# A change to a kernel

A Trainium2 kernel in Tile. Each change is traced through the code before it is run; then its result is given, and at the end why.

## The inputs

From the reference program:

~~~python
D_MODEL = 1024
BATCH = 1
SEQ = 1024
DEPTH = 1
RET_HEADS = 4
RET_DK = 256
RET_DV = 512
RET_CHUNK = 128
RET_QK_W = RET_HEADS * RET_DK
RET_V_W = RET_HEADS * RET_DV
ATT_GROUPS = ((128, 1), (512, 4), (2048, 16))
N_ATT_GROUPS = len(ATT_GROUPS)
ATT_HEADS_PER_GROUP = 4
ATT_HEAD_DIM = 128
ATT_GROUP_W = ATT_HEADS_PER_GROUP * ATT_HEAD_DIM
N_ATT_HEADS = N_ATT_GROUPS * ATT_HEADS_PER_GROUP
REL_BUCKETS = 32
REL_MAX_DIST = 2048
D_FF = 4 * D_MODEL
N_BRANCHES = 2
RMS_EPS = 1e-6
GN_EPS = 1e-5
ROPE_BASE = 10000.0
IN_SIZES = ([RET_QK_W, RET_QK_W, RET_V_W, RET_V_W]
            + [ATT_GROUP_W] * (3 * N_ATT_GROUPS)
            + [D_MODEL] * N_BRANCHES)
IN_COLS = sum(IN_SIZES)
IN_OFFSETS = [sum(IN_SIZES[:i + 1]) for i in range(len(IN_SIZES) - 1)]
kernel_name = "hybrid_retention_dilated_attn_block"
_drawn_inputs = setup_inputs
def setup_inputs(seed: int = 0) -> dict:
    key = jax.random.key(seed)
    ks = jax.random.split(key, 18)
    nrm = jax.random.normal
    f32 = jnp.float32
    return {
        "x": nrm(ks[0], (BATCH, SEQ, D_MODEL), f32),
        "c": nrm(ks[1], (BATCH, D_MODEL), f32),
        "w_ada": nrm(ks[2], (DEPTH, D_MODEL, 6 * D_MODEL), f32) * D_MODEL ** -0.5,
        "b_ada": nrm(ks[3], (DEPTH, 6 * D_MODEL), f32) * 0.02,
        "norm1_g": 1.0 + 0.02 * nrm(ks[4], (DEPTH, D_MODEL), f32),
        "w_in": nrm(ks[5], (DEPTH, D_MODEL, IN_COLS), f32) * D_MODEL ** -0.5,
        "rel_bias": nrm(ks[6], (REL_BUCKETS, N_ATT_HEADS), f32) * 0.5,
        "ret_gn_g": 1.0 + 0.02 * nrm(ks[7], (DEPTH, RET_V_W), f32),
        "ret_gn_b": 0.02 * nrm(ks[8], (DEPTH, RET_V_W), f32),
        "w_ret_out": nrm(ks[9], (DEPTH, RET_V_W, D_MODEL), f32) * RET_V_W ** -0.5,
        "w_att_out": nrm(ks[10], (DEPTH, ATT_GROUP_W, D_MODEL), f32) * ATT_GROUP_W ** -0.5,
        "w_o": nrm(ks[11], (DEPTH, D_MODEL, D_MODEL), f32) * D_MODEL ** -0.5,
        "norm2_g": 1.0 + 0.02 * nrm(ks[12], (DEPTH, D_MODEL), f32),
        "w_ff1": nrm(ks[13], (DEPTH, D_MODEL, D_FF), f32) * D_MODEL ** -0.5,
        "w_ff2": nrm(ks[14], (DEPTH, D_FF, D_MODEL), f32) * D_FF ** -0.5,
        "norm_f_g": 1.0 + 0.02 * nrm(ks[15], (D_MODEL,), f32),
    }
def setup_inputs(seed=0):
    import zlib
    import numpy as np
    out = dict(_drawn_inputs(seed))
    spreads = {}
    factors = {'norm1_g': 5.291,
     'ret_gn_g': 21.418,
     'ret_gn_b': 21.525,
     'norm2_g': 13.749,
     'norm_f_g': 21.063,
     'rel_bias': 14.762}
    for name, (base, spread) in spreads.items():
        noise = np.random.default_rng([zlib.crc32(name.encode()), seed]).standard_normal(out[name].shape)
        drawn = base * np.exp(spread * noise) if base else spread * noise
        out[name] = __import__('jax').numpy.asarray(drawn.astype(out[name].dtype))
    for name, factor in factors.items():
        out[name] = (out[name] * factor).astype(out[name].dtype)
    return out
~~~

## The kernel

This version passes the check below. Parts that the changes do not touch are left out, as marked.

~~~python
import itertools
import math
from contextlib import ExitStack
import numpy as np
import concourse.bass as bass
import concourse.tile as tile
from concourse import mybir
from concourse._compat import with_exitstack
F32 = mybir.dt.float32
F32R = mybir.dt.float32r
AF = mybir.ActivationFunctionType
ALU = mybir.AluOpType
# ... lines 13 to 111 left out
def block_kernel(ctx, tc, io, stop=None, dbg=None):
# ... lines 113 to 168 left out
    ORDER = ("11", "s1", "s3", "s2", "12", "22", "s4")
# ... lines 170 to 234 left out
        def run(self, items, sums, before=lambda q, n: None, after=lambda q, n: None, ahead=lambda q, n: False,
                rate=lambda q: 9, between=lambda q, n: None):
# ... lines 237 to 757 left out
    def u_place(i, part, j):
        name = f"uw{part}{i}{j}"
        return whl.tile([P, 1024], F32R, tag="w" + part, name=name) if i % 2 == 0 else x4(name, F32R)
    def u_block(i, blk, j):
        s, b = USEQ[i][0], ("11", "12", "21", "22").index(blk)
# ... lines 763 to 852 left out
    def more_values(ahead):
# ... lines 854 to 871 left out
        def pair_load(q):
            for part in (1, 2):
                a_load(q, part)
# ... lines 875 to 893 left out
        for i in range(len(USEQ)):
# ... lines 895 to 911 left out
            for p in range(4):
# ... lines 913 to 922 left out
                if i == last:
                    BA.prep((0, ORDER[p]))
# ... lines 925 to 955 left out
                t = x4(f"xa{name}{m}", F32R)
                XA[name, m] = t[:, :512], t[:, 512:]
            hi, lo = XA[name, m]
            nc.scalar.copy(hi, r)
            late_low(lambda lo=lo, r=r, hi=hi: nc.vector.tensor_sub(lo, r, fv(hi)))
    r_pairs = [("r", t, h) for h in range(H) for t in "qk"]
    a_pairs = [("a", g, p) for p in range(2) for g in range(3)]
    g_pairs = [("g", i) for i in range(len(GATES) // 2)]
    k_pairs = [("k", 2, p) for p in range(2)]
    s_pairs = [("s", i) for i in range(H * 3 // 4)]
    PAIRS = [{"r": r_pairs, "a": a_pairs, "g": g_pairs, "k": k_pairs, "s": s_pairs}[i].pop(0)
             for i in "rargrarkrargrarkgagasss"]
    MOD0 = 16 * len(ORDER) + 4
    NA = len(PAIRS)
    OA = {}
    def a_load(q, part):
        pair = PAIRS[q]
        src = io[{"g": "w_gate2", "a": "w_aq", "k": "w_ak2", "s": "w_rg2"}.get(pair[0]) or f"w_r{pair[1]}"]
        i = 2 * pair[1] + pair[2] if pair[0] == "a" else pair[-1]
        if q == 0 or q % 2 == 0 and part == 2:
            r = x4(f"wa{q}{part}")
        else:
            r = wraw.tile([P, 1024], F32, tag="raw", name=f"wa{q}{part}")
        nc.sync.dma_start(r, src[2 * i + part - 1])
        BA.raw[q, part] = r
    def a_place(kind, name):
        return x4(name, F32R) if kind == "x" else whl.tile([P, 1024], F32R, tag=kind, name=name)
    def a_two(name):
        t = x4(name)
        return t.rearrange("p (a b) -> p a b", a=2)
    pairs = {}
    def a_temps(name, i):
        if i == 0:
            pairs[name] = a_two(name)
        return pairs[name][:, i]
    def a_out(q, n, x, y=None):
        pair = PAIRS[q]
        if q not in OA:
            OA[q] = [x4(f"qa{q}{i}") for i in range(2)]
        i, t = int(n[0]) - 1, int(n[1]) - 1
        o, view = OA[q][i][:, 512 * t:512 * t + 512], lambda z: z
        if pair[0] in "ak" and pair[1] == 1:
            o = OA[q][i].rearrange("p (r n i) -> p r n i", r=4, n=2)[:, :, t, :]
            view = lambda z: z.rearrange("p (i r) -> p r i", r=4)
        elif pair[0] in "ak" and pair[1] == 2:
            o = OA[q][i].rearrange("p (r i) -> p r i", r=8)[:, :, 64 * t:64 * t + 64]
            view = lambda z: z.rearrange("p (i r) -> p r i", r=8)
        f = {"g": AF.Sigmoid, "s": AF.Silu}.get(pair[0], AF.Copy)
        if y is None:
            nc.scalar.activation(o, view(x), f)
        else:
            (nc.vector.tensor_add if n == "12" else nc.vector.tensor_sub)(o, view(x), view(y))
            if pair[0] in "gs":
                nc.scalar.activation(o, o, f)
        if n in ("12", "21"):
            if pair[0] == "g":
                dst = gate_d[GATES[2 * pair[1] + i]]
            elif pair[0] == "a":
                dst = aq_d[pair[2], pair[1], i]
            elif pair[0] == "k":
                dst = ak_d[pair[2], i]
            elif pair[0] == "s":
                dst = srg_d[2 * pair[1] + i]
            else:
                return
            nc.sync.dma_start(dst, OA[q][i])
    def rotate(q):
        _, t, h = PAIRS[q]
        u, v = BA.t[q]
        for hf in range(2):
            hs = slice(512 * hf, 512 * hf + 512)
            x1, x2, cos, sin = OA[q][0][:, hs], OA[q][1][:, hs], cs[:, 0, hs], cs[:, 1, hs]
            for f, o, x, y in ((nc.vector.tensor_mul, u, x2, sin), (nc.vector.tensor_mul, v, x1, sin),
                               (nc.vector.tensor_mul, x1, x1, cos), (nc.vector.tensor_mul, x2, x2, cos),
                               (nc.vector.tensor_sub, x1, x1, u), (nc.vector.tensor_add, x2, x2, v)):
                f(o, x, y)
                yield
        for i in range(2):
            nc.sync.dma_start(qk_d[h][:, 2 * (t == "k") + i], OA[q][i])
    gate_d = [dram.tile([P, S], F32, name=f"gated{i}") for i in range(16)]
# ... lines 1036 to 1043 stand in the diff
            t = cs[:, i % 2]
            if i > 1:
                m = G1 + i - 2
                nc.vector.scalar_tensor_tensor(t, t, 1.0, cb, op0=ALU.mult, op1=ALU.mult, accum_out=mods[:, m:m + 1])
            if i < NV:
                nc.sync.dma_start(t, io["w_ada"][G1 + i])
            if i == NV + 1:
                m = mods[:, G1:G1 + NV]
                nc.vector.tensor_add(m, m, vec[:, VC_BADA + G1:VC_BADA + G1 + NV])
    def queries_keys(ahead):
        for _ in range(4):
            copy_block()
        sums = [(q, n) for q in range(NA) for n in ORDER][4:]
        def before(q, n):
            if n == ORDER[0] and q + 2 < NA:
                for part in (1, 2):
                    a_load(q + 2, part)
        turns = []
        def after(q, n):
            if q == 0 and n == "22":
                gn_signs()
            if q == 3 and n == "22":
                nc.sync.dma_start(decay, io["decay"])
            if n in ("s1", "s2", "12"):
                copy_block()
            if turns:
                next(turns[0], None) or None
            if n == ORDER[-1] and PAIRS[q][0] == "r":
# ... lines 1072 to 1078 stand in the diff
            if q == NA - 1 and n == "12":
                v_base_load(0)
            if q == NA - 1 and n in ("12", "22"):
                v_w(0, int(n == "22"))
                v_low(0, int(n == "22"))
        BA.run([(q, n) for q in range(NA) for n in ORDER], sums, before, after, lambda q, n: n == "s2", lambda q: 1 if q == 0 else 2)
        while turns:
            drain(turns.pop())
        values(ahead)
    VPLAN = {"11": ("11", 1, "a"), "12": ("21", 1, "b"), "s1": ("t1", 1, "c"), "s2": ("t2", -1, "a"),
             "s3": ("t3", -1, "a"), "22": ("t4", -1, "a"), "s4": ("22", 1, "c")}
    VSEQ = [(hp, n) for hp in range(2) for n in VPLAN if n not in ("11", "12")]
    V = {"post": []}
    def v_place(i, part, j):
        name = f"vw{part}{i}{j}"
        return whl.tile([P, 1024], F32R, tag="w" + part, name=name) if i % 3 == 1 else x4(name, F32R)
    def v_load(i):
        hp, n = VSEQ[i]
        for j in range(2):
            lo = V["w", i, j] = v_place(i, "l", j)
            nc.sync.dma_start(fv(lo), wv_d[n][2 * hp + j])
    def v_w(i, j):
        lo, hi, sign = V["w", i, j], v_place(i, "h", j), float(VPLAN[VSEQ[i][1]][1])
        nc.scalar.activation(hi, fv(lo), AF.Copy, scale=sign)
        V["w", i, j] = hi, lo
        V["low", i, j] = lo, hi, sign
    def v_low(i, j):
        lo, hi, sign = V.pop(("low", i, j))
        if sign > 0:
            nc.vector.tensor_sub(lo, fv(lo), fv(hi))
        else:
            nc.vector.scalar_tensor_tensor(lo, fv(lo), -1.0, fv(hi), op0=ALU.mult, op1=ALU.subtract)
    def v_mm(i, p):
        hp, n = VSEQ[i]
        x, _, bank = VPLAN[n]
        new = n == "s1"
        if new:
            V["ps", bank, p] = ps_s(f"v{bank}{hp}{p}")
        for m in range(4):
            xh, xl = (t[:, p * P:p * P + P] for t in XA[x, m])
            wh, wl = (t[:, 512 * (m % 2):512 * (m % 2) + 512] for t in V["w", i, m // 2])
            mm3([V["ps", bank, p]], (xh, xl), [(wh, wl)], new and m == 0, m == 3, True)
    def v_post(i, p):
        hp, n = VSEQ[i]
        ps = V["ps", VPLAN[n][2], p]
        if n == "s1":
            V["r", p] = x4(f"vr{hp}{p}", F32R)
        r1, r2 = (fv(V["r", p])[:, 512 * j:512 * j + 512] for j in range(2))
        if n == "s2":
            nc.scalar.copy(r1, ps)
            return
        if n == "s1":
            nc.scalar.mul(r2, ps, -1.0)
            return
        t = V["r", p].rearrange("p (a b) -> p a b", a=2)
        if n != "s4" and i > len(VSEQ) - 4:
            t = x4(f"vo{i}{p}", F32R).rearrange("p (a b) -> p a b", a=2)
        elif n != "s4":
            t = wraw.tile([P, 2, DV], F32R, tag="raw", name=f"vo{i}{p}")
        if n == "22":
            nc.scalar.mul(t[:, 0], ps, -1.0)
            nc.vector.scalar_tensor_tensor(t[:, 1], ps, -1.0, fv(t[:, 0]), op0=ALU.mult, op1=ALU.subtract)
        else:
            src, dst = {"s3": (r2, r2), "s4": (r1, r2)}[n]
            (nc.vector.tensor_sub if n == "s3" else nc.vector.tensor_add)(dst, src, ps)
            nc.scalar.copy(t[:, 0], dst)
            nc.vector.tensor_sub(t[:, 1], dst, fv(t[:, 0]))
        blk = {"s4": "12", "s3": "22", "22": "21"}[n]
        nc.sync.dma_start(v_d[2 * hp + int(blk[0]) - 1][:, p + 4 * (int(blk[1]) - 1)], fv(t))
    def v_base(hp, p):
        V["ps", "a", p] = ps_s(f"va{hp}{p}")
        nc.scalar.copy(V["ps", "a", p], V["m", hp, p // 2][:, 512 * (p % 2):512 * (p % 2) + 512])
    def v_base_load(hp):
        for j in range(2):
            V["m", hp, j] = t = x4(f"vm{hp}{j}")
            nc.sync.dma_start(t.rearrange("p (a b) -> p a b", a=2), m11_d[hp][:, 2 * j:2 * j + 2])
    def values(ahead):
        last = len(VSEQ) - 1
        for i, (hp, n) in enumerate(VSEQ):
            if i + 2 <= last:
                v_load(i + 2)
            for p in range(4):
                v_mm(i, p)
                if V["post"]:
                    v_post(*V["post"].pop())
                V["post"].append((i, p))
                if i == 3 and p == 0:
                    v_base_load(1)
                if n == "s1" and p > 0:
                    v_base(hp, p - 1)
                if n == "s2" and p == 0:
                    v_base(hp, 3)
                if p < 2 and i < last:
                    v_w(i + 1, p)
                    if p:
                        v_low(i + 1, 0)
# ... lines 1175 to 1181 stand in the diff
                    first["release"]()
                if i == last - 1 and p in (1, 2):
                    jit_qk(p - 1)
                if i == last - 1 and p == 3:
                    ahead(2)
                if i == last and p == 0:
                    for m in range(4):
                        nc.gpsimd.dma_start(hh[2 * m][:, 512:], h12_d[m][:, 0])
                        nc.gpsimd.dma_start(hl[2 * m][:, 512:], h12_d[m][:, 1])
        v_post(*V["post"].pop())
        open_ret()
        chunk_tiles()
        for g in (1, 2):
            fetch(g)
        for i in range(2):
            R["s", i] = [R["p"].tile([P, 2, DV], F32R, name=f"state{n}{i}") for n in "hl"]
        R["state"] = R["p"].tile([P, 2, DV], F32, name="state")
        banks(False, True)
        hd["sT0"] = ps_s("sT00")
    steps.add(first_values, manual=True)
    steps.add(more_values, manual=True)
    steps.add(queries_keys, manual=True)
    RGW, n = [], 0
    for g in range(NG):
        RGW += [g - (g > 1)] * (n < 8 * len(RGW) + 1 <= n + RG[g // NC][g % NC])
        n += RG[g // NC][g % NC]
    for h in range(H):
        for c in range(NC):
            steps.add((lambda h, c: lambda ahead, *w: chunk(h, c, ahead, *w))(h, c),
                      ([wsplit(io["w_rg"][RGW.index(NC * h + c)])] if NC * h + c in RGW else []),
                      manual=True)
    A = {}
    att_ctx = ExitStack()
    right_ctx = ExitStack()
    def open_att():
        ret_ctx.close()
        r0.close()
        A["r1"] = right_ctx.enter_context(tc.tile_pool(name="right1", bufs=1, side="right", reuse_waits="tile"))
        A["p"] = att_ctx.enter_context(tc.tile_pool(name="att", bufs=1, reuse_waits="tile"))
    def ring(name, dt=F32R):
        return A["p"].tile([P, 1024], dt, tag="ring", bufs=8, name=name)
    GW = (1920, 1536, 1024)
    def pslice(g, t, blk):
        if g == 0:
            return (t[:, 0:128], 1) if blk == 0 else (t[:, 128 + 256 * (blk - 1):128 + 256 * blk], 2)
        if g == 1:
            r, n = blk // 2, blk % 2
            return (t[:, 384 * r:384 * r + 128], 1) if n == 0 else (t[:, 384 * r + 128:384 * r + 384], 2)
        return t[:, 128 * blk:128 * (blk + 1)], 1
    def tok(g, blk):
        return slice(128 * blk, 128 * blk + 128)
    def keys(g, blk):
        if g == 0 and blk > 0 or g == 1 and blk % 2 == 1:
            return slice(128 * (blk - 1), 128 * (blk + 1))
        return tok(g, blk)
    def by_blocks(ps, g):
        v = flat(ps)
        if g == 1:
            return v.rearrange("p (n i r) -> p r n i", n=2, r=4)
        if g == 2:
            return v.rearrange("p (i r) -> p r i", r=8)
        return v
    def shaped(t, g):
        if g == 1:
            return t.rearrange("p (r n i) -> p r n i", r=4, n=2)
        if g == 2:
            return t.rearrange("p (r i) -> p r i", r=8)
        return t
    SB = {
        0: [[1, 2], [3, 4], [5, 6], [7, 0]],
        1: [[1, 3], [5, 7], [0, 2, 4, 6]],
        2: [[0, 1, 2, 3], [4, 5, 6, 7]],
    }
    def bias_load(pair):
        bt = A["p"].tile([P, 1280], F32, tag="bias", name=f"bias{pair}")
        A["bias"] = bt
        for g in range(3):
            for a in range(2):
                src = bias_d[g][2 * pair + a]
                if g < 2:
# ... lines 1262 to 1716 left out
    def r_x_load(i):
        n, c = RSEQ[i]
        b = RPLAN[n][0]
        for m in range(4):
            h = 2 * c + m // 2
            src = y_d[h][:, YB.index(b)] if b in YB else yt_d[b][h]
# ... lines 1723 to 1751 left out
    def r_place(i, part, s):
        name = f"rw{part}{i}{s}"
        if i == 0:
            return G["p"].tile([P, 1024], F32R, tag="g0", bufs=8, name=name)
        if i % 3 == 1:
            return whl.tile([P, 1024], F32R, tag="w" + part, name=name)
# ... lines 1758 to 1935 left out
    def w1_load(q, part):
        if q < 2:
            t = G["p"].tile([P, 1024], F32, tag="g1", bufs=8, name=f"w1r{q}{part}")
        elif q < 3:
            t = wraw.tile([P, 1024], F32, tag="raw", name=f"w1r{q}{part}")
        else:
            t = G["p"].tile([P, 1024], F32, tag="g0", bufs=8, name=f"w1r{q}{part}")
        nc.sync.dma_start(t, io["w_ff1"][2 * q + part - 1])
        BF.raw[q, part] = t
# ... lines 1945 to 1974 left out
    def a_sums(q, part):
        e, o = M["out", q]
        r = A["r1"].tile([P, 2, 512], F32, tag="att", bufs=8, name=f"as{q}{part}")
        if part == 0:
# ... lines 1979 to 1985 left out
        nc.sync.dma_start(xs_d[q // 4][:, 3 + 2 * part:5 + 2 * part, q % 4], r)
# ... lines 1987 to 2001 left out
    def ff1(ahead):
# ... lines 2003 to 2079 left out
        for q in (3, 4):
            for part in (1, 2):
                w1_load(q, part)
# ... lines 2083 to 2087 left out
        sums = [(q, n) for q in range(2, NQ) for n in ORDER if (q, n) not in ((2, "11"), (2, "12"))]
# ... lines 2089 to 2091 left out
        def before(q, n):
            if q > 2 and n == ORDER[0] and q + 2 < NQ:
                for part in (1, 2):
                    w1_load(q + 2, part)
# ... lines 2096 to 2099 left out
        late.update({(q + 1, n): (q, part) for q in range(3, 4 * NS) for part, n in enumerate(("11", "s1"))})
# ... lines 2101 to 2131 left out
    def b_raw(c, b, s):
# ... lines 2133 to 2135 left out
        nc.sync.dma_start(t, io["w_ff2s"][(4 * c + ("11", "12", "21", "22").index(b)) * 2 + s])
# ... lines 2137 to 2460 left out
~~~

## The check

Each version is built for the chip and then run in the instruction-level simulator with its race detector on. The run must end, and the outputs must be finite and agree with the reference within bounds. A version can fail by a data race, a semaphore race, a deadlock, NaN or inf, wrong values, a read of memory that it has not written, or a refusal by the build. The simulator fills memory that was never written with NaN and refuses most reads of bytes that still belong to an earlier tile. Tile gives a tile its slot at its first write; tiles of one tag take their slots in the order in which the code first writes them, while other ready work may be reordered; a deadlock over slots is found when the kernel is built.

## Change 1, to the kernel above

~~~diff
--- before.py
+++ after.py
@@ -1036,8 +1036,8 @@
     BA = Blocks("qa", XA, ["x"] * 4 + ["wh", "wl"] * 3, lambda kind: True, a_place, a_two, a_temps, a_out)
     NV = 32
     turn = {"n": 0, "i": 0}
-    def mod_turn():
-        turn["n"] += 1
+    def mod_turn(part=1):
+        turn["n"] += part
         while turn["i"] < NV + 2 and 4 * turn["n"] > 7 * turn["i"]:
             i = turn["i"]
             turn["i"] += 1
@@ -1072,7 +1072,7 @@
                 while turns:
                     drain(turns.pop())
                 turns.append(rotate(q))
-            if q * len(ORDER) + ORDER.index(n) >= MOD0:
+            if q * len(ORDER) + ORDER.index(n) >= MOD0 and q < NA - 1:
                 mod_turn()
             if q == NA - 1 and n in ("s1", "s4"):
                 v_load(n == "s4")
@@ -1175,7 +1175,7 @@
                 if p == 2 and i < last:
                     v_low(i + 1, 1)
                 if i > 1:
-                    mod_turn()
+                    mod_turn(0.75)
                 if i == last - 2 and p == 2:
                     fetch(0)
                 if i == last - 2 and p == 3:
~~~

### Trace

1. The hunks in order.
 - `mod_turn(part=1)` adds `part` to `turn["n"]`. It drives the two halves of `cs`, `cb`, columns of `mods`, and the loads of `io["w_ada"]`.
 - In `after`, the call gains `and q < NA - 1`, so the last pair makes no turns.
 - In `values`, the call becomes `mod_turn(0.75)`. No tag, shape, bank or explicit semaphore changes.

2. Does a fractional count reach an instruction? `turn["n"]` is used only in `4 * turn["n"] > 7 * turn["i"]`. All indices, `cs[:, i % 2]`, `m = G1 + i - 2` and `w_ada[G1 + i]`, come from the integer `turn["i"]`. Multiples of 0.75 are exact in floating point. No operand changes.

3. Calls in `after`: `"rargrarkrargrarkgagasss"` has 23 letters, so NA = 23. `MOD0` = 16*7+4 = 116. Before, indices 116 to 160 gave 45 turns. Now q = 22 (154 to 160) is excluded, leaving 116 to 153, which is 38 turns.

4. Calls in `values`: VPLAN has seven names less two, over two hp, so VSEQ has 10 entries and `last` = 9. `i > 1` gives 8*4 = 32 calls worth 24. The final n is 62; it was 77.

5. Is every column still made? Trip i runs once 4n > 7i. The last, i = 33 = NV + 1, needs n > 57.75. 38 + 0.75k exceeds that at k = 27 (58.25). Call 27 is `values` i = 8, p = 2. So all 32 columns and the closing `tensor_add` are emitted, with five calls to spare. The loop stops by `turn["i"] < NV + 2`. Formerly this came at k = 13, i = 5, p = 0.

6. First trips: at n = 1, 4 > 0 runs trip 0, which loads `w_ada[G1]` into `cs[:, 0]`; at n = 2, 8 > 7 runs trip 1 into `cs[:, 1]`. Trip 2 at n = 4 (16 > 14) reads half 0 into column G1, then reloads that half with G1+2. A middle trip: at n = 38, 152 > 147 has run trip 21. Then n = 38.75 gives 155 > 154, so trip 22 runs at the first `values` call. One trip per call at most, since 4 or 3 units are added against 7.

7. Are the halves of `cs` still safe? In each trip the read and in-place write `scalar_tensor_tensor(t, t, ...)` stand before the load into the same `t`; Tile derives the read-after-write and write-after-read waits from those accesses. The ordering within a trip is unaltered. The last rotation is started by the last "r", q = 14, and its turns begin at index 116 as before, so its cos/sin reads come no later relative to the first load.

8. What follows the moved trips? After `values` i = 7, p = 3, k = 24 and n = 56; 224 > 217 has run trip 31, but 224 > 224 is false, so trip 32 remains. That same p ends with `first["release"]()`. Trip 32 then comes at i = 8, p = 0 (227 > 224). Call p = 1 gives 230, not above 231. Trip 33 comes at p = 2. Both read and write `cs` and read `cb` after the release; formerly all trips preceded it. Does that release cover `cs` or `cb`? Its definition and the pool of `cs` are among the lines left out. If it did cover them, `jit_qk(0)` at p = 1 would stand between the two trips. The printed lines do not establish that, so this stays open.

9. Are `mods` columns read too early? The final add is emitted in the `mod_turn` of i = 8, p = 2, before `ahead(2)` at p = 3 and before `open_ret()` and the `chunk` steps. Printed lines contain no earlier read of `mods[:, G1:]`. `jit_qk` has no printed body.

10. Neighbours on VectorE: the q = 22 work loses seven turns and `values` gains trips among `v_low` and `v_post`. These touch `V` tiles, not `cs` or `mods`. No PSUM operand is in the moved instruction, so no bank rule is involved. No tile is allocated in `mod_turn`, so first-write order of every tag is kept.

11. Weighing: counts suffice, data order is preserved, and no slot order changes. The riskiest access is trips 32 and 33 on `cs` after `first["release"]()`; no printed line ties that release to `cs`. The line that closes completion is `4 * turn["n"] > 7 * turn["i"]` with n = 62. The forecast is a pass, with real doubt from the release.

Verdict before the run: it passes the check (chance of passing: 54 in 100).

### Result

The version passed the check.

## Why change 1 passed

A near version read memory that it had not written, or went out of bounds:

~~~text
RuntimeError: Attempt to read data for sbuf tensor mods_73 (id: 8) accessed memory that's partially uninitialized
~~~

From that version to this one:

~~~diff
--- before.py
+++ after.py
@@ -1176,5 +1176,5 @@
                     v_low(i + 1, 1)
                 if i > 1:
-                    mod_turn(0.6)
+                    mod_turn(0.75)
                 if i == last - 2 and p == 2:
                     fetch(0)
~~~

The change lowers the final count in `turn["n"]`, and the loop `while turn["i"] < NV + 2 and 4 * turn["n"] > 7 * turn["i"]` must still reach trip 33. That trip writes the last column through `accum_out=mods[:, m:m + 1]` with `m = G1 + 31`, and under `if i == NV + 1` it adds the bias over all 32 columns. It needs n above 57.75.

With q = 22 excluded, `after` gives 38 turns, and `values` makes 32 calls. At `mod_turn(0.75)` the total is 62, and trip 33 runs at the 27th call, i = 8, p = 2, at n = 58.25, ahead of `ahead(2)` and `open_ret()`.

The near version's `mod_turn(0.6)` ends at 38 + 19.2 = 57.2. Trip 32 runs by its 31st call (56.6; sums of 0.6 are not exact, so the 30th, at about 56, may already run it), but 228.8 > 231 is false, so trip 33 is never emitted. Column G1 + 31 is not written and the bias add is missing. The message names `mods_73` as "partially uninitialized", which fits. The reader is not named; likely it is a later read of that column. The rule comes from the code's inequality, and the message confirms it.

The trace in hindsight. The forecast was right. Step 5 decided it: 38 + 0.75k passes 57.75 first at k = 27, within 32 calls, so trip 33 is emitted. In step 7 "its turns" has to mean the calls of `mod_turn`; the rotation's own steps begin at index 105. Step 8 left open whether `first["release"]()` covers `cs` or `cb`, since trips 32 and 33 now follow it; that rested on left-out lines. The pass settles it for the check, not for the chip. Step 9 also rested on the unprinted body of `jit_qk`; the run shows that no read of `mods` comes before its write in the simulator.

To carry over. When a change alters how often, or by how much, a paced emitter advances, compute its final count against the threshold of its last trip, and check that this trip is emitted before the results are read.
